# A change to a kernel

A Trainium2 kernel in Tile for eight cores. Each change is traced through the code before it is run; then its result is given, and at the end why.

## The reference

~~~python
import jax, jax.numpy as jnp
from jax import lax
import numpy as np
D_MODEL = 1024
BATCH = 1
SEQ = 1024
DEPTH = 1
HGRN_WIDTH = D_MODEL
HGRN_HEADS = 8
HGRN_EXPAND = HGRN_WIDTH // HGRN_HEADS
HGRN_HEAD_V = HGRN_WIDTH // HGRN_HEADS
HGRN_FDIM = HGRN_HEADS * HGRN_EXPAND
GLA_HEADS = 4
GLA_KEY = D_MODEL // 2
GLA_VAL = D_MODEL
GLA_HEAD_K = GLA_KEY // GLA_HEADS
GLA_HEAD_V = GLA_VAL // GLA_HEADS
GLA_GATE_RANK = 16
GLA_GATE_TAU = 16.0
N_BRANCH = 2
CHUNK = 64
EPS = 1e-6
F_FLOOR = 1e-20
IN_SPLITS = (HGRN_FDIM, HGRN_FDIM, HGRN_WIDTH, HGRN_WIDTH,
             GLA_KEY, GLA_KEY, GLA_VAL, GLA_VAL,
             GLA_GATE_RANK,
             N_BRANCH * D_MODEL)
D_IN = sum(IN_SPLITS)
IN_OFFSETS = tuple(int(v) for v in np.cumsum(IN_SPLITS)[:-1])
kernel_name = "hybrid_hgrn2_gla_adaln"
def rms_norm(x, w):
    xf = x.astype(jnp.float32)
    y = xf * lax.rsqrt(jnp.mean(xf * xf, axis=-1, keepdims=True) + EPS)
    return (y * w.astype(jnp.float32)).astype(x.dtype)
def chunked_gated_linear_attention(q, k, v, log_a, scale):
    B, T, H, K = q.shape
    V = v.shape[-1]
    n = T // CHUNK
    f32 = jnp.float32
    def to_chunks(t):
        return t.astype(f32).reshape(B, n, CHUNK, H, t.shape[-1]).transpose(1, 0, 3, 2, 4)
    qc, kc, vc, gc = to_chunks(q * scale), to_chunks(k), to_chunks(v), to_chunks(log_a)
    causal = jnp.tril(jnp.ones((CHUNK, CHUNK), dtype=bool))[:, :, None]
    def step(S, inp):
        qi, ki, vi, gi = inp
        b = jnp.cumsum(gi, axis=2)
        o_inter = jnp.einsum('bhck,bhkv->bhcv', qi * jnp.exp(b), S)
        diff = b[:, :, :, None, :] - b[:, :, None, :, :]
        decay = jnp.where(causal, jnp.exp(jnp.minimum(diff, 0.0)), 0.0)
        scores = jnp.einsum('bhtk,bhsk,bhtsk->bhts', qi, ki, decay)
        o_intra = jnp.einsum('bhts,bhsv->bhtv', scores, vi)
        b_last = b[:, :, -1:, :]
        S_new = S * jnp.exp(b_last[:, :, 0, :])[..., None] + jnp.einsum(
            'bhsk,bhsv->bhkv', ki * jnp.exp(b_last - b), vi)
        return S_new, o_inter + o_intra
    S0 = jnp.zeros((B, H, K, V), f32)
    _, o = lax.scan(step, S0, (qc, kc, vc, gc))
    return o.transpose(1, 0, 3, 2, 4).reshape(B, T, H, V).astype(v.dtype)
def hgrn2_branch(hq, hf, hi, hz, lb, norm_w):
    B, T, _ = hq.shape
    q = jax.nn.silu(hq).reshape(B, T, HGRN_HEADS, HGRN_EXPAND)
    fr = hf.astype(jnp.float32).reshape(B, T, HGRN_HEADS, HGRN_EXPAND)
    lb = jnp.clip(lb.astype(jnp.float32), 0.0, 1.0).reshape(HGRN_HEADS, HGRN_EXPAND)
    f = lb + (1.0 - lb) * jax.nn.sigmoid(fr)
    log_f = jnp.log(jnp.maximum(f, F_FLOOR))
    k = (1.0 - lb) * jax.nn.sigmoid(-fr)
    v = hi.reshape(B, T, HGRN_HEADS, HGRN_HEAD_V)
    o = chunked_gated_linear_attention(q, k, v, log_f, 1.0)
    o = rms_norm(o.reshape(B, T, HGRN_WIDTH), norm_w)
    return o * jax.nn.silu(hz)
def gla_branch(gq, gk, gv, gz, ga, alpha_w, alpha_b, norm_w):
    B, T, _ = gq.shape
    q = gq.reshape(B, T, GLA_HEADS, GLA_HEAD_K)
    k = gk.reshape(B, T, GLA_HEADS, GLA_HEAD_K)
    v = gv.reshape(B, T, GLA_HEADS, GLA_HEAD_V)
    log_a = jax.nn.log_sigmoid((ga @ alpha_w + alpha_b).astype(jnp.float32)) / GLA_GATE_TAU
    log_a = log_a.reshape(B, T, GLA_HEADS, GLA_HEAD_K)
    o = chunked_gated_linear_attention(q, k, v, log_a, GLA_HEAD_K ** -0.5)
    o = rms_norm(o, norm_w)
    return o.reshape(B, T, GLA_VAL) * jax.nn.silu(gz)
def setup_float32(seed: int = 0) -> dict:
    key = jax.random.key(0)
    ks = jax.random.split(key, 16)
    f32 = jnp.float32
    nrm = lambda k, shape, s: jax.random.normal(k, shape, f32) * s
    return {
        "x": nrm(ks[0], (BATCH, SEQ, D_MODEL), 1.0),
        "c": nrm(ks[1], (BATCH, D_MODEL), 1.0),
        "ada_w": nrm(ks[2], (DEPTH, D_MODEL, 3 * D_MODEL), 0.5 * D_MODEL ** -0.5),
        "ada_b": nrm(ks[3], (DEPTH, 3 * D_MODEL), 0.01),
        "norm_w": 1.0 + nrm(ks[4], (DEPTH, D_MODEL), 0.02),
        "w_in": nrm(ks[5], (DEPTH, D_MODEL, D_IN), D_MODEL ** -0.5),
        "hgrn_lb_logits": nrm(ks[6], (DEPTH, HGRN_FDIM), 0.5),
        "hgrn_norm_w": 1.0 + nrm(ks[7], (DEPTH, HGRN_WIDTH), 0.02),
        "gla_alpha_w": nrm(ks[8], (DEPTH, GLA_GATE_RANK, GLA_KEY), GLA_GATE_RANK ** -0.5),
        "gla_alpha_b": nrm(ks[9], (DEPTH, GLA_KEY), 0.1),
        "gla_norm_w": 1.0 + nrm(ks[10], (DEPTH, GLA_HEAD_V), 0.02),
        "w_branch": nrm(ks[11], (DEPTH, N_BRANCH, HGRN_WIDTH, D_MODEL), HGRN_WIDTH ** -0.5),
        "w_out": nrm(ks[12], (DEPTH, D_MODEL, D_MODEL), D_MODEL ** -0.5),
        "final_norm_w": 1.0 + nrm(ks[13], (D_MODEL,), 0.02),
    }
def reference_float32(x, c, ada_w, ada_b, norm_w, w_in, hgrn_lb_logits, hgrn_norm_w, gla_alpha_w,
              gla_alpha_b, gla_norm_w, w_branch, w_out, final_norm_w):
    B, T, _ = x.shape
    c_act = jax.nn.silu(c)
    p = jax.nn.softmax(hgrn_lb_logits.astype(jnp.float32), axis=0)
    lb_all = jnp.cumsum(p, axis=0) - p[0:1]
    for l in range(DEPTH):
        mod = c_act @ ada_w[l] + ada_b[l]
        shift, scale, gate = jnp.split(mod, 3, axis=-1)
        h = rms_norm(x, norm_w[l]) * (1.0 + scale[:, None, :]) + shift[:, None, :]
        proj = h @ w_in[l]
        hq, hf, hi, hz, gq, gk, gv, gz, ga, mg = jnp.split(proj, IN_OFFSETS, axis=-1)
        y_h = hgrn2_branch(hq, hf, hi, hz, lb_all[l], hgrn_norm_w[l])
        y_g = gla_branch(gq, gk, gv, gz, ga, gla_alpha_w[l], gla_alpha_b[l], gla_norm_w[l])
        u_h = y_h @ w_branch[l, 0]
        u_g = y_g @ w_branch[l, 1]
        mg = jax.nn.sigmoid(mg.reshape(B, T, N_BRANCH, D_MODEL))
        merged = mg[:, :, 0] * u_h + mg[:, :, 1] * u_g
        x = x + gate[:, None, :] * (merged @ w_out[l])
    return rms_norm(x, final_norm_w)
_drawn_inputs = setup_float32
def setup_float32(seed=0):
    import zlib
    import numpy as np
    out = dict(_drawn_inputs(seed))
    spreads = {}
    factors = {'ada_b': 8.0,
     'norm_w': 8.0,
     'hgrn_norm_w': 8.0,
     'gla_alpha_b': 8.0,
     'gla_norm_w': 8.0,
     'final_norm_w': 2.741}
    for name, (base, spread) in spreads.items():
        noise = np.random.default_rng([zlib.crc32(name.encode()), seed]).standard_normal(out[name].shape)
        drawn = base * np.exp(spread * noise) if base else spread * noise
        out[name] = __import__('jax').numpy.asarray(drawn.astype(out[name].dtype))
    for name, factor in factors.items():
        out[name] = (out[name] * factor).astype(out[name].dtype)
    return out
def setup_inputs():
    return {k: jnp.asarray(v).astype(jnp.bfloat16) for k, v in setup_float32(0).items()}
def reference(**inputs):
    out = reference_float32(**{k: v.astype(jnp.float32) for k, v in inputs.items()})
    return jax.tree.map(lambda v: v.astype(jnp.bfloat16), out)
~~~

## The kernel

This version passes the check below. Parts that the changes do not touch are left out, as marked.

~~~python
import numpy as np
import ml_dtypes
import concourse.bass as bass
from concourse import mybir
A = mybir.AluOpType
F = mybir.ActivationFunctionType
BF = mybir.dt.bfloat16
F32 = mybir.dt.float32
U16 = mybir.dt.uint16
I32 = mybir.dt.int32
EPS = 1e-6
F_FLOOR = 1e-20
# ... lines 13 to 32 left out
def kernel(tc, ins, outs):
# ... lines 34 to 41 left out
    for n in MASKED:
        m = (s // (2 * n) == t // (2 * n)) & (s % (2 * n) < n) & (t % (2 * n) >= n)
        masks.append(np.broadcast_to(m[:, None, :], (128, 4, 32)))
# ... lines 45 to 49 left out
    ident_d = nc.inline_tensor(ident_np, name="c_ident")
    masks_d = nc.inline_tensor(masks_np, name="c_masks")
    dmask_d = nc.inline_tensor(dmask_np, name="c_dmask")
    pair_d = nc.inline_tensor(pair_np, name="c_pair")
    with (
        tc.manual_schedule(engines={mybir.EngineType.SP}),
        tc.sbuf_pool(name="c", bufs=1) as cp,
        tc.sbuf_pool(name="w", bufs=2) as wp,
        tc.sbuf_pool(name="ov", bufs=1) as ovp,
        tc.psum_pool(name="mm", bufs=4) as mmp,
        tc.psum_pool(name="at", bufs=4) as atp,
    ):
        pid = nc.sync.partition_id()
        head = nc.sync.snap(pid >> 1)
        def ov(shape, name, kb):
            return ovp.tile(shape, BF, name=name, offset=kb * 1024)
        def after(dma, ins_, cls=mybir.DependencyClass.Sync):
            tc.add_manual_dep(
                dma.ins, ins_.ins.name, mybir.DependencyInfo(cls, mybir.DependencyReason.DATA), reason="order"
            )
        cvec = cp.tile([128, 8], BF, name="cvec")
        nc.sync.dma_start(out=cvec[:], in_=ins["c"][0].rearrange("(p k) -> p k", k=8))
        adab = cp.tile([128, 3], BF, name="adab")
        nc.gpsimd.dma_start(out=adab[:], in_=ins["ada_b"][0].rearrange("(j p) -> p j", p=128))
        ident = cp.tile([128, 128], BF, name="ident")
        nc.gpsimd.dma_start(out=ident[:], in_=ident_d[:])
        normw = cp.tile([128, 8], BF, name="normw")
        nc.gpsimd.dma_start(out=normw[:], in_=ins["norm_w"][0].rearrange("(k p) -> p k", p=128))
        alpha_b = cp.tile([128, 1], BF, name="alpha_b")
        nc.gpsimd.dma_start(out=alpha_b[:], in_=ins["gla_alpha_b"][0].rearrange("(p o) -> p o", o=1))
        hnw = cp.tile([128, 1], BF, name="hnw")
        nc.gpsimd.dma_start(out=hnw[:], in_=ins["hgrn_norm_w"][0].rearrange("(p o) -> p o", o=1))
        gnw = cp.tile([128, 1], BF, name="gnw")
        nc.gpsimd.dma_start(out=gnw[:], in_=ins["gla_norm_w"][0].rearrange("(p o) -> p o", o=1))
        w_in_v = w_in.rearrange("(k p) d -> p k d", p=128)
        xv = x.rearrange("(j p) d -> j p d", p=128)
        xt = []
        def load_x(j):
            xj = ov([128, 1024], f"x{j}", 16 + 2 * j)
            xt.append(xj)
            return nc.sync.dma_start(out=xj[:], in_=xv[j])
# ... lines 91 to 104 stand in the diff
        nc.vector.memset(w_ga[:], 0.0)
        alpha_w = cp.tile([128, 128], BF, name="alpha_w")
        nc.vector.memset(alpha_w[:], 0.0)
        mod = cp.tile([128, 8, 3], F32, name="mod")
        rcvs = {
            (br, h): cp.tile([128, 8, 2, 64], BF, name=f"rcv{br}{h}") for br in range(2) for h in range(2)
        }
        exch = tc.collective(
            replica_groups=GROUPS, shared_outs=[mod[:]] + [t[:] for t in rcvs.values()], sems=5
        )
        cc = exch.__enter__()
        csg = cp.tile([128, 8], F32, name="csg")
        nc.scalar.activation(csg[:], cvec[:], F.Sigmoid)
        csil = cp.tile([128, 8], BF, name="csil")
        nc.vector.tensor_tensor(out=csil[:], in0=csg[:], in1=cvec[:], op=A.mult)
        mps = mmp.tile([128, 512], F32, name="mps", tag="mm")
        for j in range(3):
            for k in range(8):
                nc.tensor.matmul(
                    mps[:, j : j + 1], lhsT=ada[:, k, 128 * j : 128 * j + 128], rhs=csil[:, k : k + 1],
                    start=(k == 0), stop=(k == 7),
                )
        mymod = cp.tile([128, 3], F32, name="mymod")
        mm_i = nc.vector.tensor_tensor(out=mymod[:], in0=mps[:, 0:3], in1=adab[:], op=A.add)
        inc = cc.remote_dma_broadcast_einops(mod[:], mymod[:], remote_sem=cc.sems[4], repeat="R p f -> S p R f")
        cc.wait_inc(cc.sems[4], inc, acquire=[mod[:]])
# ... lines 131 to 137 stand in the diff
            after(nc.gpsimd.dma_start(**kw), mm_i)
        for g in range(4):
            late_dma(out=alpha_w[32 * g : 32 * g + 16, :], in_=ins["gla_alpha_w"][0])
        masks_t = cp.tile([128, 5, 4, 32], U16, name="masks_t")
        late_dma(out=masks_t[:], in_=masks_d[:])
        dmask = cp.tile([128, 4, 32], BF, name="dmask")
        late_dma(out=dmask[:], in_=dmask_d[:])
        w_v = ov([128, 8, 256], "w_v", 4)
        nc.sync.dma_start(out=w_v[:, :, 0:128], in_=w_in_v[:, :, bass.ds(2048 + pid * 128, 128)])
        nc.sync.dma_start(out=w_v[:, :, 128:256], in_=w_in_v[:, :, bass.ds(5120 + pid * 128, 128)])
        w_gk, _ = load_w("gk", 4608 + head * 128, 8)
        w_gq, _ = load_w("gq", 4096 + head * 128, 10)
        w_hz, _ = load_w("hz", 3072 + pid * 128, 12)
        w_gz, _ = load_w("gz", 6144 + pid * 128, 14)
        pair = cp.tile([128, 128], F32, name="pair")
        late_dma(out=pair[:], in_=pair_d[:])
        fnw = cp.tile([128, 512], BF, name="fnw")
        fw = ins["final_norm_w"]
        for hh in range(2):
            late_dma(
                out=fnw[64 * hh : 64 * hh + 64, :],
                in_=fw[512 * hh : 512 * hh + 512].unsqueeze(0).to_broadcast([64, 512]),
            )
        wb = cp.tile([128, 2, 8, 1024], BF, name="wb")
        def load_wb(br):
            for k2 in range(4):
                nc.sync.dma_start(
                    out=wb[:, br, 2 * k2 : 2 * k2 + 2],
# ... lines 166 to 194 stand in the diff
        hT = cp.tile([128, 8, 1024], BF, name="hT")
        gsc = cp.tile([128, 8], F32, name="gsc")
        shf = cp.tile([128, 8], F32, name="shf")
        gatc = cp.tile([128, 8], BF, name="gatc")
        modv = mod[:].rearrange("p a b -> p (a b)")
        def norm(h):
            for jj in range(4):
                j = 4 * h + jj
                if jj % 2 == 0:
                    sq = ov([128, 1024], f"sqa{j}", 38)
                    nc.scalar.activation(sq[:], xt[j][:], F.Square, accum_out=ssx[:, j : j + 1])
                else:
                    sq = ov([128, 1024], f"sqd{j}", 40)
                    nc.vector.scalar_tensor_tensor(
                        out=sq[:], in0=xt[j][:], scalar=1.0, in1=xt[j][:], op0=A.mult, op1=A.mult,
                        accum_out=ssx[:, j : j + 1],
                    )
            sl = slice(4 * h, 4 * h + 4)
            rsqrt(rx[:, sl], ssx[:, sl], 4, 1.0 / 1024)
            for jj in range(4):
                j = 4 * h + jj
                nc.vector.tensor_scalar(
                    out=xt[j][:], in0=xt[j][:], scalar1=rx[:, j : j + 1], scalar2=None, op0=A.mult
                )
        def transp(h):
            for k2 in range(4):
                tp = atp.tile([128, 2, 512], BF, name="tp", tag="at")
                for kk in range(2):
                    k = 2 * k2 + kk
                    for jj in range(4):
                        nc.tensor.transpose(
                            tp[:, kk, 128 * jj : 128 * jj + 128], xt[4 * h + jj][:, 128 * k : 128 * k + 128], ident[:]
                        )
                for kk in range(2):
                    k = 2 * k2 + kk
                    dst = hT[:, k, 512 * h : 512 * h + 512]
                    if kk == 0:
                        nc.vector.tensor_scalar(
                            out=dst, in0=tp[:, kk], scalar1=gsc[:, k : k + 1], scalar2=shf[:, k : k + 1],
                            op0=A.mult, op1=A.add,
                        )
                    else:
                        nc.scalar.activation(
                            dst, tp[:, kk], F.Identity, scale=gsc[:, k : k + 1], bias=shf[:, k : k + 1]
                        )
        norm(0)
        nc.vector.scalar_tensor_tensor(out=gsc[:], in0=modv[:, 8:16], scalar=1.0, in1=normw[:], op0=A.add, op1=A.mult)
        nc.vector.tensor_copy(out=shf[:], in_=modv[:, 0:8])
        transp(0)
        def proj(wt, h):
            ps = mmp.tile([128, 512], F32, name="pj", tag="mm")
            for k in range(8):
                nc.tensor.matmul(
                    ps[:], lhsT=wt[:, k, :], rhs=hT[:, k, 512 * h : 512 * h + 512],
                    start=(k == 0), stop=(k == 7),
                )
            return ps
        def ct(ps):
            return ps[:].rearrange("p (c t) -> p c t", c=4)
        def tcv(ap):
            return ap.rearrange("p t c -> p c t")
        V = cp.tile([128, 8, 256], BF, name="V")
        def hgrn_in(h):
            tot = wp.tile([128, 256, 4], F32, name="toth", tag="tot", bufs=3)
            k1 = wp.tile([128, 128, 4], BF, name="k1h", tag="k1", bufs=3)
            ps = proj(w_hf, h)
            nc.scalar.activation(tcv(tot[:, 0:128, :]), ct(ps), F.Sigmoid)
            nc.scalar.activation(tcv(k1[:]), ct(ps), F.Sigmoid, scale=-1.0)
            nc.vector.tensor_scalar(
                out=tot[:, 0:128, :], in0=tot[:, 0:128, :], scalar1=F_FLOOR, scalar2=None, op0=A.max
            )
            ps = proj(w_hq, h)
            sg = wp.tile([128, 512], BF, name="sg", tag="sg")
            nc.scalar.activation(sg[:], ps[:], F.Sigmoid)
            q0 = wp.tile([128, 128, 4], BF, name="q0h", tag="q0", bufs=3)
            nc.vector.tensor_tensor(out=tcv(q0[:]), in0=ct(ps), in1=sg[:].rearrange("p (c t) -> p c t", c=4), op=A.mult)
            return tot, q0, k1
        def gla_dec():
            tots = []
            for h in range(2):
                gps = atp.tile([128, 512], F32, name="gaps", tag="at")
                for kk in range(2):
                    for g in range(4):
                        k = 2 * g + kk
                        nc.tensor.matmul(
                            gps[32 * g : 32 * g + 32, :], lhsT=w_ga[:, k, :], rhs=hT[:, k, 512 * h : 512 * h + 512],
                            start=(kk == 0), stop=(kk == 1), skip_group_check=True,
                        )
                ga = wp.tile([128, 512], BF, name="ga", tag="sg")
                nc.vector.tensor_copy(out=ga[:], in_=gps[:])
                ps = mmp.tile([128, 512], F32, name="alp", tag="mm")
                nc.tensor.matmul(ps[:], lhsT=alpha_w[:], rhs=ga[:], start=True, stop=True)
                tot = wp.tile([128, 256, 4], F32, name="totg", tag="tot", bufs=3)
                nc.scalar.activation(tcv(tot[:, 0:128, :]), ct(ps), F.Softplus, scale=-1.0, bias=nalpha[:])
                tots.append(tot)
            for tot in tots:
                nc.scalar.activation(tot[:, 0:128, :], tot[:, 0:128, :], F.Exp, scale=-1.0 / 16.0)
            return tots
        def gla_qk(h):
            ps = proj(w_gk, h)
            k1 = wp.tile([128, 128, 4], BF, name="k1g", tag="k1", bufs=3)
            nc.scalar.activation(tcv(k1[:]), ct(ps), F.Copy)
            ps = proj(w_gq, h)
            q0 = wp.tile([128, 128, 4], BF, name="q0g", tag="q0", bufs=3)
            nc.scalar.activation(tcv(q0[:]), ct(ps), F.Copy, scale=128.0 ** -0.5)
            return q0, k1
        def vproj(h):
            for jj in range(2):
                ps = mmp.tile([128, 2, 256], F32, name="vps", tag="mm")
                for b in range(2):
                    tb = 4 * h + 2 * jj + b
                    for k in range(8):
                        nc.tensor.matmul(
                            ps[:, b, :], lhsT=hT[:, k, 128 * tb : 128 * tb + 128], rhs=w_v[:, k, :],
                            start=(k == 0), stop=(k == 7), skip_group_check=True,
                        )
                tb = 4 * h + 2 * jj
                nc.scalar.activation(V[:, tb : tb + 2, :], ps[:], F.Copy)
# ... lines 313 to 319 stand in the diff
            )
            return sz
        NPAIR = 127
        tq = [cp.tile([128, NPAIR, 2, 4], BF, name=f"tq{i}") for i in range(2)]
        tk = [cp.tile([128, NPAIR, 2, 4], BF, name=f"tk{i}") for i in range(2)]
        asb = [cp.tile([128, 4, 128], BF, name=f"asb{i}") for i in range(2)]
        for i in range(2):
            for j in (
                nc.gpsimd.memset(tq[i][:, :, 0, :], 1.0),
                nc.gpsimd.memset(tk[i][:, :, 1, :], 1.0),
                nc.gpsimd.memset(asb[i][:], 0.0),
# ... lines 331 to 342 stand in the diff
            nc.scalar.activation(tk[br][:, :, 0, :], tv[:, :, 1, :], F.Copy)
            nc.scalar.activation(tq[br][:, :, 1, :], tv[:, :, 0, :], F.Copy)
            qs, ks = {}, {1: k1}
            q1 = wp.tile([128, 128, 4], BF, name="q1", tag="q1")
            nc.vector.tensor_tensor(out=q1[:], in0=q0[:], in1=tot[:, 0:128, :], op=A.mult)
            qs[1] = q1
            for n in LEVELS:
# ... lines 350 to 361 stand in the diff
                        in0=src[:, b0 * n : b1 * n].rearrange("p (b n) c -> p b n c", n=n),
                        in1=mul.unsqueeze(2).to_broadcast([128, b1 - b0, n, 4]),
                        op=A.mult,
                    )
                qs[2 * n], ks[2 * n] = qn, kn
            return dict(tot=tot, q0=q0, k1=k1, qs=qs, ks=ks)
        def att_b(br, h, st):
            q0, k1, qs, ks = st["q0"], st["k1"], st["qs"], st["ks"]
            sc0 = atp.tile([128, 4, 4, 32], F32, name="sc0", tag="at")
            sc1 = atp.tile([128, 3, 4, 32], F32, name="sc1", tag="at")
            plan = [(q0, k1, sc0, 0), (qs[1], ks[1], sc0, 1), (qs[2], ks[2], sc0, 2), (qs[4], ks[4], sc0, 3),
                    (qs[8], ks[8], sc1, 0), (qs[16], ks[16], sc1, 1)]
            for q, k, ps, idx in plan:
                for c in range(4):
                    for i in range(4):
                        nc.tensor.matmul(
                            ps[32 * i : 32 * i + 32, idx, c, :],
                            lhsT=k[:, 32 * i : 32 * i + 32, c], rhs=q[:, 32 * i : 32 * i + 32, c],
                            start=True, stop=True, skip_group_check=True,
                        )
            for c in range(4):
                for i in (0, 2):
                    nc.tensor.matmul(
                        sc1[32 * i : 32 * i + 32, 2, c, :],
                        lhsT=ks[32][:, 32 * i : 32 * i + 32, c], rhs=qs[32][:, 32 * i + 32 : 32 * i + 64, c],
                        start=True, stop=True, skip_group_check=True,
                    )
            sc2 = atp.tile([128, 4, 64], F32, name="sc2", tag="at")
            for c in range(4):
                nc.tensor.matmul(
                    sc2[0:64, c, :], lhsT=ks[64][:, 0:64, c], rhs=qs[64][:, 64:128, c],
                    start=True, stop=True, skip_group_check=True,
                )
            d = wp.tile([128, 4, 32], BF, name="dg", tag="dg")
            nc.vector.tensor_tensor(out=d[:], in0=sc0[:, 0], in1=dmask[:], op=A.mult)
            for li, (ps, idx) in enumerate(((sc0, 1), (sc0, 2), (sc0, 3), (sc1, 0), (sc1, 1))):
                nc.vector.copy_predicated(out=d[:], mask=masks_t[:, li], data=ps[:, idx])
            a = asb[br]
            for i in range(4):
                nc.vector.tensor_copy(
                    out=a[32 * i : 32 * i + 32, :, 32 * i : 32 * i + 32], in_=d[32 * i : 32 * i + 32]
                )
            for i in (0, 2):
                nc.scalar.activation(
                    a[32 * i : 32 * i + 32, :, 32 * i + 32 : 32 * i + 64], sc1[32 * i : 32 * i + 32, 2], F.Copy
                )
            nc.scalar.activation(a[0:64, :, 64:128], sc2[0:64], F.Copy)
            ktp = atp.tile([128, 4, 128], BF, name="ktp", tag="at")
            for c in range(4):
                nc.tensor.transpose(ktp[:, c, :], ks[128][:, :, c], ident[:])
            kt = wp.tile([128, 4, 128], BF, name="kt", tag="kt")
            nc.vector.tensor_copy(out=kt[:], in_=ktp[:])
            st["kt"] = kt
        def att_c(br, h, st, sz):
            tot, qs, kt, a = st["tot"], st["qs"], st["kt"], asb[br]
            u = atp.tile([128, 4, 128], F32, name="u", tag="at")
            vs = slice(128 * br, 128 * br + 128)
            nu = 4 if h == 0 else 3
            for c in range(nu):
                nc.tensor.matmul(
                    u[:, c, :], lhsT=kt[:, c, :], rhs=V[:, 4 * h + c, vs], start=True, stop=True, skip_group_check=True
                )
            sbf = []
            cur = S.get(br)
            if cur is not None:
                sb = wp.tile([128, 128], BF, name="sb", tag=f"sb{br}", bufs=4)
                nc.scalar.activation(sb[:], cur[:], F.Copy)
                sbf.append(sb)
            else:
                sbf.append(None)
            for c in range(nu):
                nxt = wp.tile([128, 128], F32, name="S", tag=f"S{br}", bufs=2)
                if cur is None:
                    nc.vector.tensor_copy(out=nxt[:], in_=u[:, c, :])
                else:
                    nc.vector.scalar_tensor_tensor(
                        out=nxt[:], in0=cur[:], scalar=tot[:, 254, c : c + 1], in1=u[:, c, :], op0=A.mult, op1=A.add
                    )
                cur = nxt
                if c < 3:
                    sb = wp.tile([128, 128], BF, name="sb", tag=f"sb{br}", bufs=4)
                    nc.scalar.activation(sb[:], cur[:], F.Copy)
                    sbf.append(sb)
            S[br] = cur
            o = atp.tile([128, 4, 128], F32, name="o", tag="at")
            for c in range(4):
                nc.tensor.matmul(
                    o[:, c, :], lhsT=V[:, 4 * h + c, vs], rhs=a[:, c, :], start=True, stop=(sbf[c] is None),
                    skip_group_check=True,
                )
                if sbf[c] is not None:
                    nc.tensor.matmul(
                        o[:, c, :], lhsT=sbf[c][:], rhs=qs[128][:, :, c], start=False, stop=True,
                        skip_group_check=True,
                    )
            ov_ = o[:].rearrange("p c t -> p (c t)")
            pay = wp.tile([128, 8, 2, 64], BF, name="pay", tag="pay")
            o2 = wp.tile([128, 512], BF, name="o2", tag="o2")
            nc.scalar.activation(o2[:], ov_, F.Square)
            ssp = atp.tile([128, 512], F32, name="ssp", tag="at")
            nc.tensor.matmul(ssp[:], lhsT=ones[:], rhs=o2[:], start=True, stop=True)
            nc.vector.tensor_tensor(
                out=pay[:, :, 0, :], in0=ov_.rearrange("p (s j) -> p s j", s=8),
                in1=sz[:].rearrange("p (s j) -> p s j", s=8), op=A.mult,
            )
            nc.scalar.activation(pay[:, :, 1, :], ssp[:].rearrange("p (s j) -> p s j", s=8), F.Copy)
            rcv = rcvs[br, h]
            rs = cc.sems[2 * br + h]
            inc = cc.remote_dma_broadcast_einops(
                rcv[:].rearrange("p r f j -> p r (f j)"), pay[:].rearrange("p s f j -> p s (f j)"),
                remote_sem=rs, rearrange="R p S f -> S p R f",
# ... lines 473 to 481 stand in the diff
        load_wb(0)
        xown = []
        for h in range(2):
            xo = cp.tile([128, 512], BF, name=f"xown{h}")
            xs = x[bass.ds(h * 512 + pid * 64, 64), :]
# ... lines 487 to 493 stand in the diff
            for k2 in range(2):
                nc.sync.dma_start(
                    out=wt[:, 4 * k2 : 4 * k2 + 4],
# ... lines 497 to 522 stand in the diff
        wo = ov([128, 8, 1024], "wo", 0)
        for k2 in range(4):
            nc.sync.dma_start(
                out=wo[:, 2 * k2 : 2 * k2 + 2],
                in_=ins["w_out"][0].rearrange("(k p) d -> p k d", p=128)[:, 2 * k2 : 2 * k2 + 2],
            )
        nc.vector.tensor_copy(out=gatc[:], in_=modv[:, 16:24])
        gate = wp.tile([128, 1024], BF, name="gate", tag="tot", bufs=3)
        for hh in range(2):
            gps = mmp.tile([128, 512], F32, name="gps", tag="mm")
            for b in range(4):
                nc.tensor.matmul(
                    gps[:, 128 * b : 128 * b + 128],
                    lhsT=gatc[:, 4 * hh + b : 4 * hh + b + 1].to_broadcast([128, 128]), rhs=ident[:],
                    start=True, stop=True, skip_group_check=True,
                )
# ... lines 539 to 583 stand in the diff
            nc.vector.tensor_tensor(
# ... lines 585 to 625 stand in the diff
            sps = mmp.tile([128, 512], F32, name="sps", tag="mm")
            nc.tensor.matmul(sps[:, 0:1], lhsT=pair[:], rhs=sf[:], start=True, stop=True)
            rf = wp.tile([128, 1], F32, name="rf", tag="rf")
            rsqrt(rf[:], sps[:, 0:1], 1, 1.0 / 1024)
            y = wp.tile([128, 512], BF, name="yf", tag="sg")
            nc.vector.scalar_tensor_tensor(
                out=y[:], in0=ops[:], scalar=rf[:], in1=fnw[:], op0=A.mult, op1=A.mult
            )
            inc = fc.remote_dma_broadcast_einops(fin[:, h], y[:], remote_sem=fc.sems[h], repeat="R p f -> S p R f")
            fc.wait_inc(fc.sems[h], inc, acquire=[fin[:, h]])
# ... lines 636 to 647 stand in the diff
~~~

## The check

Each version is built for the chip and then run in the instruction-level simulator with its race detector on. The run must end, and the outputs must be finite and agree with the reference within bounds. A version can fail by a data race, a semaphore race, a deadlock, NaN or inf, wrong values, a read of memory that it has not written, or a refusal by the build. The simulator fills memory that was never written with NaN and refuses most reads of bytes that still belong to an earlier tile. Tile gives a tile its slot at its first write; tiles of one tag take their slots in the order in which the code first writes them, while other ready work may be reordered; a deadlock over slots is found when the kernel is built. The race detector takes semaphore waits and drains, with what follows from them, as order. Queue order serves between TensorE's matmuls and transposes, except in the row-tile case below; on another engine it does not order a compute instruction's write after an earlier compute instruction's read, whatever the distance. It also counts as data races, when nothing orders them, two engines on one PSUM bank and 32-partition quadrant, reads included; two matmuls from different row tiles of one tiling mode into one bank and quadrant; and two Pool instructions in which different Q7 cores both read or both write the same 16 partitions, the cores being counted from each operand's start partition. A wait on an engine's compute instruction covers its earlier compute instructions. Most reads of SBUF or PSUM bytes last written under another tensor's name are refused, padding included.

## Change 1, to the kernel above

~~~diff
--- before.py
+++ after.py
@@ -91,14 +91,16 @@
         def load_w(name, col, kb):
             wt = ov([128, 8, 128], "w_" + name, kb)
             return wt, nc.sync.dma_start(out=wt[:], in_=w_in_v[:, :, bass.ds(col, 128)])
-        load_x(0)
-        load_x(1)
+        for j in range(4):
+            load_x(j)
         ada = ov([128, 8, 384], "ada", 32)
         nc.sync.dma_start(out=ada[:], in_=ins["ada_w"][0].rearrange("(p k) n -> p k n", k=8))
-        load_x(2)
-        load_x(3)
+        load_x(4)
+        load_x(5)
         ones = cp.tile([128, 128], BF, name="ones")
         nc.vector.memset(ones[:], 1.0)
+        c128 = cp.tile([128, 1], BF, name="c128")
+        nc.vector.memset(c128[:], 1.0 / 128)
         eps = cp.tile([128, 1], F32, name="eps")
         nc.vector.memset(eps[:], EPS)
         w_ga = cp.tile([128, 8, 32], BF, name="w_ga")
@@ -131,7 +133,7 @@
         w_hf, d0 = load_w("hf", 1024 + pid * 128, 0)
         after(d0, mm_i)
         w_hq, _ = load_w("hq", pid * 128, 2)
-        for j in range(4, 8):
+        for j in range(6, 8):
             load_x(j)
         nc.sync.dma_start(out=w_ga[:, :, 0:16], in_=w_in_v[:, :, 7168:7184])
         def late_dma(**kw):
@@ -166,29 +168,20 @@
                     in_=ins["w_branch"][0, br].rearrange("(k p) d -> p k d", p=128)[:, 2 * k2 : 2 * k2 + 2],
                 )
         load_wb(1)
-        nalpha = cp.tile([128, 1], F32, name="nalpha")
-        nc.vector.tensor_scalar(out=nalpha[:], in0=alpha_b[:], scalar1=-1.0, scalar2=None, op0=A.mult)
-        nwf = cp.tile([128, 2], F32, name="nwf")
-        nc.vector.tensor_copy(out=nwf[:, 0:1], in_=hnw[:])
-        nc.vector.tensor_copy(out=nwf[:, 1:2], in_=gnw[:])
         def rsqrt(dst, src, n, inv):
             v = wp.tile([128, n], F32, name="nwv", tag=f"nwv{n}", bufs=1)
             nc.vector.tensor_scalar(out=v[:], in0=src, scalar1=inv, scalar2=EPS, op0=A.mult, op1=A.add)
-            i = wp.tile([128, n], I32, name="nwi", tag=f"nwi{n}", bufs=1)
-            nc.vector.tensor_scalar(
-                out=i[:], in0=v[:].bitcast(I32), scalar1=1, scalar2=None, op0=A.arith_shift_right
-            )
             yi = wp.tile([128, n], I32, name="nwy", tag=f"nwy{n}", bufs=1)
             nc.vector.tensor_scalar(
-                out=yi[:], in0=i[:], scalar1=-1.0, scalar2=float(0x5F3759DF), op0=A.mult, op1=A.add
+                out=yi[:], in0=v[:].bitcast(I32), scalar1=-0.5, scalar2=float(0x5F3759DF), op0=A.mult, op1=A.add
             )
             y = yi[:].bitcast(F32)
             a = wp.tile([128, n], F32, name="nwa", tag=f"nwa{n}", bufs=1)
-            for it in range(3):
+            for it in range(2):
                 nc.vector.tensor_tensor(out=a[:], in0=y, in1=y, op=A.mult)
                 nc.vector.scalar_tensor_tensor(out=a[:], in0=a[:], scalar=-0.5, in1=v[:], op0=A.mult, op1=A.mult)
                 nc.vector.scalar_tensor_tensor(
-                    out=(dst if it == 2 else y), in0=a[:], scalar=1.5, in1=y, op0=A.add, op1=A.mult
+                    out=(dst if it == 1 else y), in0=a[:], scalar=1.5, in1=y, op0=A.add, op1=A.mult
                 )
         ssx = cp.tile([128, 8], F32, name="ssx")
         rx = cp.tile([128, 8], F32, name="rx")
@@ -313,7 +306,7 @@
         def zgate(wt, h, br):
             ps = proj(wt, h)
             sg = wp.tile([128, 512], BF, name="sgz", tag="sg")
-            nc.scalar.activation(sg[:], ps[:], F.Sigmoid)
+            lastsig.append(nc.scalar.activation(sg[:], ps[:], F.Sigmoid))
             sz = wp.tile([128, 512], BF, name=f"sz{br}", tag=f"sz{br}")
             nc.vector.scalar_tensor_tensor(
                 out=sz[:], in0=ps[:], scalar=nwf[:, br : br + 1], in1=sg[:], op0=A.mult, op1=A.mult
@@ -331,12 +324,12 @@
             ):
                 pass
         S = {}
-        def att_a(br, h, tot, q0, k1):
+        def att_a(br, h, tot, q0, k1, pool_heavy):
             for n in LEVELS:
                 o0, nb = _level_off(n), 128 // n
                 o1 = _level_off(2 * n) if n < 64 else 254
                 src = tot[:, o0 : o0 + nb, :].rearrange("p (b two) c -> p b two c", two=2)
-                nc.vector.tensor_tensor(
+                (nc.gpsimd if pool_heavy else nc.vector).tensor_tensor(
                     out=tot[:, o1 : o1 + nb // 2, :], in0=src[:, :, 0, :], in1=src[:, :, 1, :], op=A.mult
                 )
             tv = tot[:, 0:254, :].rearrange("p (b two) c -> p b two c", two=2)
@@ -350,12 +343,14 @@
                 nb, po = 128 // n, _level_off(n) // 2
                 qn = wp.tile([128, 128, 4], BF, name=f"q{2*n}", tag=f"q{2*n}")
                 kn = wp.tile([128, 128, 4], BF, name=f"k{2*n}", tag=f"k{2*n}")
-                hb = nb // 2
+                hb = nb if pool_heavy else nb // 2
                 for eng, src, dst, tt, b0, b1 in (
                     (nc.gpsimd, ks[n], kn, tk, 0, hb),
                     (nc.vector, ks[n], kn, tk, hb, nb),
                     (nc.vector, qs[n], qn, tq, 0, nb),
                 ):
+                    if b0 == b1:
+                        continue
                     mul = tt[br][:, po : po + nb // 2].rearrange("p b two c -> p (b two) c")[:, b0:b1]
                     eng.tensor_tensor(
                         out=dst[:, b0 * n : b1 * n].rearrange("p (b n) c -> p b n c", n=n),
@@ -473,9 +468,29 @@
             )
             cc.wait_inc(rs, inc, acquire=[rcv[:]])
             return rcv
+        lastsig = []
+        def rs_g(rcv_list, sig):
+            ts, rrs = [], []
+            for h, rcv in enumerate(rcv_list):
+                t = wp.tile([128, 4, 64], F32, name="ssg", tag=f"ssg{h}", bufs=1)
+                r2 = rcv[:].rearrange("p (g two) f j -> p g two f j", two=2)
+                nc.vector.tensor_tensor(out=t[:], in0=r2[:, :, 0, 1, :], in1=r2[:, :, 1, 1, :], op=A.add)
+                ln = nc.scalar.activation(t[:], t[:], F.Ln, scale=1.0 / 256, bias=eps[:])
+                after(ln, sig, mybir.DependencyClass.NoSync)
+                ts.append(t)
+            for h, t in enumerate(ts):
+                r = wp.tile([128, 4, 64], BF, name="rrg", tag=f"rrg{h}", bufs=1)
+                lastsig.append(nc.scalar.activation(r[:], t[:], F.Exp, scale=-0.5))
+                rrs.append(r)
+            return rrs
         hin0 = hgrn_in(0)
         norm(1)
         transp(1)
+        nalpha = cp.tile([128, 1], F32, name="nalpha")
+        nc.gpsimd.tensor_scalar(out=nalpha[:], in0=alpha_b[:], scalar1=-1.0, scalar2=None, op0=A.mult)
+        nwf = cp.tile([128, 2], F32, name="nwf")
+        nc.gpsimd.tensor_copy(out=nwf[:, 0:1], in_=hnw[:])
+        nc.gpsimd.tensor_copy(out=nwf[:, 1:2], in_=gnw[:])
         hown = cp.tile([128, 8, 2, 64], BF, name="hown")
         for h in range(2):
             nc.sync.dma_start(out=hown[:, :, h, :], in_=hT[:, :, bass.ds(h * 512 + pid * 64, 64)])
@@ -487,7 +502,7 @@
             for hh in range(2):
                 nc.sync.dma_start(out=xo[64 * hh : 64 * hh + 64, :], in_=xs[:, 512 * hh : 512 * hh + 512])
             xown.append(xo)
-        mgs = cp.tile([128, 16, 2, 64], BF, name="mgs")
+        mgs = cp.tile([128, 2, 2, 512], BF, name="mgs")
         w_mg = []
         for q in range(4):
             wt = ov([128, 8, 512], f"w_mg{q}", 16 + 8 * q)
@@ -497,26 +512,27 @@
                     in_=w_in_v[:, 4 * k2 : 4 * k2 + 4, 7184 + 512 * q : 7184 + 512 * q + 512],
                 )
             w_mg.append(wt)
-        stH0 = att_a(0, 0, *hin0)
+        stH0 = att_a(0, 0, *hin0, False)
         totg = gla_dec()
         q0, k1 = gla_qk(0)
         vproj(0)
         att_b(0, 0, stH0)
-        stG0 = att_a(1, 0, totg[0], q0, k1)
+        stG0 = att_a(1, 0, totg[0], q0, k1, True)
         szh0 = zgate(w_hz, 0, 0)
         rH0 = att_c(0, 0, stH0, szh0)
         szg0 = zgate(w_gz, 0, 1)
         q0, k1 = gla_qk(1)
+        stG1 = att_a(1, 1, totg[1], q0, k1, True)
         att_b(1, 0, stG0)
-        stG1 = att_a(1, 1, totg[1], q0, k1)
         rG0 = att_c(1, 0, stG0, szg0)
         vproj(1)
         hin1 = hgrn_in(1)
         att_b(1, 1, stG1)
-        stH1 = att_a(0, 1, *hin1)
+        stH1 = att_a(0, 1, *hin1, False)
         szg1 = zgate(w_gz, 1, 1)
         rG1 = att_c(1, 1, stG1, szg1)
         szh1 = zgate(w_hz, 1, 0)
+        rsg = rs_g([rG0, rG1], lastsig[-1])
         att_b(0, 1, stH1)
         rH1 = att_c(0, 1, stH1, szh1)
         exch.__exit__(None, None, None)
@@ -539,45 +555,22 @@
             nc.scalar.activation(gate[:, 512 * hh : 512 * hh + 512], gps[:], F.Copy)
         for k in range(8):
             nc.gpsimd.tensor_tensor(out=wo[:, k], in0=wo[:, k], in1=gate[:], op=A.mult)
-        def mg():
-            for q in range(4):
-                ps = mmp.tile([128, 4, 128], F32, name="mgp", tag="mm")
-                for b in range(4):
-                    for k in range(8):
-                        nc.tensor.matmul(
-                            ps[:, b, :], lhsT=w_mg[q][:, k, 128 * b : 128 * b + 128],
-                            rhs=hown[:, k].rearrange("p a b -> p (a b)"),
-                            start=(k == 0), stop=(k == 7), skip_group_check=True,
-                        )
-                sig = nc.scalar.activation(
-                    mgs[:, 4 * q : 4 * q + 4].rearrange("p b a j -> p b (a j)"), ps[:], F.Sigmoid
-                )
-            return sig
-        fin = hT[:].rearrange("p (h q) (r d) -> p h (q r) d", h=2, r=2)
-        def rs_g(rcv_list, lastsig):
-            ts, rrs = [], []
-            for h, rcv in enumerate(rcv_list):
-                t = wp.tile([128, 4, 64], F32, name="ssg", tag=f"ssg{h}", bufs=1)
-                r2 = rcv[:].rearrange("p (g two) f j -> p g two f j", two=2)
-                nc.vector.tensor_tensor(out=t[:], in0=r2[:, :, 0, 1, :], in1=r2[:, :, 1, 1, :], op=A.add)
-                ln = nc.scalar.activation(t[:], t[:], F.Ln, scale=1.0 / 256, bias=eps[:])
-                after(ln, lastsig, mybir.DependencyClass.NoSync)
-                ts.append(t)
-            for h, t in enumerate(ts):
-                r = wp.tile([128, 4, 64], BF, name="rrg", tag=f"rrg{h}", bufs=1)
-                nc.scalar.activation(r[:], t[:], F.Exp, scale=-0.5)
-                rrs.append(r)
-            return rrs
-        def branch(br, y, half):
-            ps = mmp.tile([128, 4, 64], F32, name="ups", tag="mm")
-            for b in range(4):
-                ob = 4 * half + b
-                for k in range(8):
+        def pair_gemm(lhs, rhs, name):
+            ps = mmp.tile([128, 512], F32, name=name, tag="mm")
+            for k in range(8):
+                for hh in range(2):
                     nc.tensor.matmul(
-                        ps[:, b, :], lhsT=wb[:, br, k, 128 * ob : 128 * ob + 128], rhs=y(k),
+                        ps[64 * hh : 64 * hh + 64, :], lhsT=lhs(k), rhs=rhs(k, hh),
                         start=(k == 0), stop=(k == 7), skip_group_check=True,
                     )
             return ps
+        def mg(br, h):
+            ps = pair_gemm(lambda k: hown[:, k, h, :], lambda k, hh: w_mg[2 * br + hh][:, k, :], "mgp")
+            sig = nc.scalar.activation(mgs[:, br, h, :], ps[:], F.Sigmoid)
+            after(sig, lastsig[-1], mybir.DependencyClass.NoSync)
+        fin = hT[:].rearrange("p (h q) (r d) -> p h (q r) d", h=2, r=2)
+        def branch(br, y):
+            return pair_gemm(y, lambda k, hh: wb[:, br, k, 512 * hh : 512 * hh + 512], "ups")
         def tail_g(h, rcv, rr):
             r2 = rcv[:].rearrange("p (g two) f j -> p g two f j", two=2)
             yg = wp.tile([128, 8, 64], BF, name="yg", tag="yg", bufs=1)
@@ -585,41 +578,53 @@
                 out=yg[:].rearrange("p (g two) j -> p g two j", two=2), in0=r2[:, :, :, 0, :],
                 in1=rr[:].unsqueeze(2).to_broadcast([128, 4, 2, 64]), op=A.mult,
             )
-            m = wp.tile([128, 8, 64], BF, name="mg1", tag="mg1")
-            for half in range(2):
-                ps = branch(1, lambda k: yg[:, k, :], half)
-                sl = slice(4 * half, 4 * half + 4)
-                nc.vector.tensor_tensor(out=m[:, sl], in0=ps[:], in1=mgs[:, 8 + 4 * half : 12 + 4 * half, h, :], op=A.mult)
+            ps = branch(1, lambda k: yg[:, k, :])
+            m = wp.tile([128, 512], BF, name="mg1", tag="mg1")
+            nc.vector.tensor_tensor(out=m[:], in0=ps[:], in1=mgs[:, 1, h, :], op=A.mult)
             return m
-        def tail_h(h, rcv, m1):
-            sh_ = wp.tile([128, 1, 64], F32, name="ssh", tag="ssh", bufs=1)
-            nc.vector.tensor_reduce(
-                out=sh_[:, 0, :], in_=rcv[:, :, 1, :].rearrange("p r j -> p j r"), op=A.add, axis=mybir.AxisListType.X
-            )
-            rr = wp.tile([128, 1, 64], F32, name="rrh", tag="rrh", bufs=1)
-            rsqrt(rr[:, 0, :], sh_[:, 0, :], 64, 1.0 / 1024)
-            mgr = wp.tile([128, 8, 64], BF, name="mgr", tag="mgr", bufs=1)
-            nc.vector.tensor_tensor(
-                out=mgr[:], in0=mgs[:, 0:8, h, :], in1=rr[:].to_broadcast([128, 8, 64]), op=A.mult
-            )
-            ops = mmp.tile([128, 512], F32, name="ops", tag="mm")
-            for hh in range(2):
-                nc.tensor.matmul(
-                    ops[64 * hh : 64 * hh + 64, :], lhsT=ident[:, 64 * hh : 64 * hh + 64], rhs=xown[h][:],
-                    start=True, stop=False, skip_group_check=True,
-                )
-            mt = wp.tile([128, 8, 64], BF, name="mt", tag="mt", bufs=1)
-            for half in range(2):
-                ps = branch(0, lambda k: rcv[:, k, 0, :], half)
-                sl = slice(4 * half, 4 * half + 4)
-                nc.vector.tensor_tensor(out=mt[:, sl], in0=ps[:], in1=mgr[:, sl], op=A.mult)
-                nc.vector.tensor_tensor(out=mt[:, sl], in0=mt[:, sl], in1=m1[:, sl], op=A.add)
-            for k in range(8):
+        def rs_h(rcv):
+            ps = mmp.tile([128, 512], F32, name="shp", tag="mm")
+            for q in range(8):
                 for hh in range(2):
                     nc.tensor.matmul(
-                        ops[64 * hh : 64 * hh + 64, :], lhsT=mt[:, k, :], rhs=wo[:, k, 512 * hh : 512 * hh + 512],
-                        start=False, stop=(k == 7), skip_group_check=True,
+                        ps[64 * hh : 64 * hh + 64, 0:1], lhsT=rcv[:, q, 1, :], rhs=c128[:],
+                        start=(q == 0), stop=(q == 7), skip_group_check=True,
                     )
+            rr = wp.tile([128, 1], F32, name="rrh", tag="rrh")
+            rsqrt(rr[:], ps[:, 0:1], 1, 1.0 / 1024)
+            return rr
+        def tail_h(h, rcv, m1, rr):
+            tps = mmp.tile([128, 4, 128], F32, name="tps", tag="mm")
+            for b in range(4):
+                nc.tensor.matmul(
+                    tps[:, b, :], lhsT=m1[:, 128 * b : 128 * b + 128], rhs=ident[:],
+                    start=True, stop=False, skip_group_check=True,
+                )
+            ops = mmp.tile([128, 512], F32, name="ops", tag="mm")
+            nc.tensor.matmul(ops[:], lhsT=ident[:], rhs=xown[h][:], start=True, stop=False, skip_group_check=True)
+            ps = branch(0, lambda k: rcv[:, k, 0, :])
+            m0 = wp.tile([128, 512], BF, name="mg0", tag="mg0", bufs=1)
+            mt = wp.tile([128, 4, 128], BF, name="mt", tag="mt", bufs=1)
+            for half in range(2):
+                sl = slice(256 * half, 256 * half + 256)
+                nc.vector.scalar_tensor_tensor(
+                    out=m0[:, sl], in0=ps[:, sl], scalar=rr[:], in1=mgs[:, 0, h, sl], op0=A.mult, op1=A.mult
+                )
+            for b in range(4):
+                nc.tensor.matmul(
+                    tps[:, b, :], lhsT=m0[:, 128 * b : 128 * b + 128], rhs=ident[:],
+                    start=False, stop=True, skip_group_check=True,
+                )
+            nc.vector.tensor_copy(out=mt[:, 0:2], in_=tps[:, 0:2])
+            nc.scalar.activation(mt[:, 2:4], tps[:, 2:4], F.Copy)
+            for b in range(4):
+                for kh in range(2):
+                    for hh in range(2):
+                        nc.tensor.matmul(
+                            ops[64 * hh : 64 * hh + 64, :], lhsT=mt[:, b, 64 * kh : 64 * kh + 64],
+                            rhs=wo[:, 4 * kh + b, 512 * hh : 512 * hh + 512],
+                            start=False, stop=(b == 3 and kh == 1), skip_group_check=True,
+                        )
             sq = wp.tile([128, 512], BF, name="sqf", tag="o2")
             sf = wp.tile([128, 1], F32, name="sf", tag="sf")
             nc.scalar.activation(sq[:], ops[:], F.Square, accum_out=sf[:])
@@ -636,12 +641,15 @@
             ov_ = out[0, 512 * h : 512 * h + 512, :].rearrange("(r j) d -> j r d", r=8)
             for hh, eng in ((0, nc.sync), (1, nc.scalar)):
                 eng.dma_start(out=ov_[:, :, 512 * hh : 512 * hh + 512], in_=fin[64 * hh : 64 * hh + 64, h])
-        lastsig = mg()
-        rsg = rs_g([rG0, rG1], lastsig)
+        for br in (1, 0):
+            for h in range(2):
+                mg(br, h)
         fin_x = tc.collective(replica_groups=GROUPS, shared_outs=[fin], sems=2, stream="fin")
         fc = fin_x.__enter__()
+        rrh0 = rs_h(rH0)
         m0 = tail_g(0, rG0, rsg[0])
-        tail_h(0, rH0, m0)
         m1 = tail_g(1, rG1, rsg[1])
-        tail_h(1, rH1, m1)
+        tail_h(0, rH0, m0, rrh0)
+        rrh1 = rs_h(rH1)
+        tail_h(1, rH1, m1, rrh1)
         fin_x.__exit__(None, None, None)
~~~

### Trace

**1. The hunks in order.**
- Loads: x0–x3, then `ada`, then x4 and x5. `c128` [128,1] BF is new.
- `nalpha` and `nwf` move to Pool, after `transp(1)`.
- `rsqrt`: shift folded into a multiply by -0.5, two Newton rounds, `nwi` gone.
- `zgate` appends its sigmoid to `lastsig`.
- `att_a`: `pool_heavy` moves level products and all k products to Pool.
- `rs_g` moves inside the exchange; `att_a(1,1)` now precedes `att_b(1,0)`.
- `mgs` becomes [128,2,2,512]. `pair_gemm` puts two 64-row halves in one bank.
- `rs_h` is new. `tail_h` uses `tps`, `m0`, `mt` and a whole-width start of `ops`. The final calls are reordered.

**2. Loads and overlays.** x4 sits at 16+8=24 KiB and x5 at 26, each 2 KiB, ending at 28. `ada` spans 32 to 38 and the squares lie at 38 and 40. No overlap arises. `xt` is appended in order 0..5, then 6, 7, so `xt[j]` stays right.

**3. The moved constants.** `nalpha` is first read in `gla_dec`, and `nwf` first in `zgate(w_hz, 0, 0)`; both calls stand after the new writes. The Pool operands are SBUF tiles from partition 0, so each Q7 core keeps its own 16 partitions. Tile adds the waits.

**4. rsqrt.** The integer bits of `v` go through fp32 arithmetic, which rounds at about 2^30 to steps near 64 to 128 and barely moves the first guess. Two rounds take a relative error of about 3.4% to about 0.2%, then to roughly 5e-6, well below bf16. `dst if it == 1 else y` writes the destination on the last round.

**5. att_a on Pool.** With `pool_heavy`, `hb = nb`, so the vector entry has b0 = b1 and is skipped. At n=1 Pool covers 0..128; at n=64 it covers 0..2. The `mul` slice has nb entries, as `[:, b0:b1]` needs. All operands are in SBUF and start at partition 0. Level products write `o1` onwards and read from `o0`, disjoint ranges.

**6. Does the moved `att_a(1,1)` lock slots?** Tags q2..q128 have two buffers: H0 takes one, G0 the other, and G1 needs H0's. H0's last reader, `qs[128]` in `att_c(0, 0, stH0, szh0)`, stands earlier. H1 needs G0's, released by `att_c(1, 0, stG0, szg0)`, also earlier. For `tot` with three buffers the order is toth, totg, totg, toth, gate; the fourth waits for H0 as well. `tq[1]` and `tk[1]` are rewritten by G1, but `att_b` does not read them. The new order therefore leaves no cycle.

**7. rs_g before the exit of `exch`.** Its adds read `rcvs[1, h]` inside the exchange. `cc.wait_inc(rs, inc, acquire=[rcv[:]])` in `att_c` acquires those bytes before the read is written. `lastsig[-1]` at that call is the sigmoid of `zgate(w_hz, 1, 0)`, already appended. The later `after(sig, lastsig[-1], ...)` names an Exp, whose inputs do not need `mg`, so no loop forms.

**8. pair_gemm and mg.** hh=0 writes partitions 0–63 and hh=1 writes 64–127 of one bank. The Trainium skill's PSUM page says a starting matmul clears written-bits over the bank times the quadrants written; the halves own quadrants 0–1 and 2–3. At k=0 each clears only its own; at k=3 and k=7 each adds. They are column tiles with full K, not row tiles. `mgs[:, br, h, :]` then has row 64·hh+j, column d, matching `ps`.

**9. rs_h.** `rcv[:, q, 1, :]` holds per-head sums repeated on all 128 partitions, because `ssp` was made with `ones`. Contracting 128 rows with 1/128 restores the sum, and q=0..7 add in fp32. Both halves write column 0, so `ps[:, 0:1]` is fully written. `c128` is memset at the start.

**10. Slots of the tail.** Tag "mm" has four banks. In `tail_h`, `tps`, `ops` and `ups` are live together; `sps` comes when the first and third can be free. `mg1` has two buffers for m0 and m1, and `yg` waits only for its earlier branch. No cycle. SBUF does not grow, since `mgr`, the old `mt`, `ssh` and the 64-wide tiles of `rsqrt` go.

**11. tail_h: the `tps` groups.** `tps` is [128,4,128] F32, 4·128·4 = 2048 bytes: exactly one bank, all four quadrants. The first loop runs

`tps[:, b, :], lhsT=m1[:, 128 * b : 128 * b + 128], rhs=ident[:], start=True, stop=False`

for b = 0, 1, 2, 3. Does a later start harm an earlier, still open group?
- b=0: clears the bank's bits, writes columns 0–127 and sets their bits.
- b=1: clears the whole bank, including bits of 0–127, then writes and sets 128–255.
- b=3: clears all again; afterwards only bits of columns 384–511 are set. The data of b=0..2 remain, with clear bits.

Then the branch matmuls use another bank, and `m0` is made. The second loop has `lhsT=m0[...]`, `start=False, stop=True`:
- b=0: bits clear, so it overwrites the m1 transpose with the m0 transpose.
- b=1 and b=2: likewise.
- b=3: bits set, so it adds.

The same PSUM page warns that two groups open at once in one bank and quadrant cannot both use the start flag, and that no error is raised. `skip_group_check=True` is given on these calls.

**12. Can order rescue it?** A sum would survive only if each later start ran after the earlier block's closing matmul. The starting matmuls need just `m1` and `ident`, are written ahead of the branch, and the closing ones need `m0`, which needs that whole branch plus `rr`. The starts thus run first on TensorE. By contrast, `o` in `att_c` closes each c before starting the next c, so it does not lose a part.

**13. Size of the loss.** `mt[:, 0:2]` and `mt[:, 2:3]` carry only the HGRN share; for 3 of every 4 blocks of 128 features the gated GLA branch vanishes from `merged`. `gla_norm_w` is scaled by 8, so that share is comparable to the rest, and it passes through `w_out` into all outputs. The values stay finite, because overwritten PSUM was written by real matmuls.

**14. Rest of tail_h.** `ops[:]` starts once over 128 partitions, and the later half-row adds find set bits, so it is sound. `mt[:, b, 64·kh:...]` pairs with `wo[:, 4 * kh + b]`, feature 512·kh+128·b+d, which agrees. The Vector and Scalar reads of `tps` share a bank, and Tile serializes a same-bank pair of two engines.

**15. Weighing.** No race, deadlock, space or legality fault came out of the printed lines. The `tps` bits are the one fault, certain for both values of h. The forecast is finite output with the GLA share missing from three quarters of the merged features.

Verdict before the run: it gives wrong values (chance of passing: 5 in 100).

### Result

The version gave wrong values.

~~~text
AssertionError: relative error 6.473299e-01 > 2e-2
assert 0.647329869914742 < 0.02
~~~

## Trying a fix

Step 11 found it: the reported 0.647 against the 2e-2 bound fits `tps`, where the starts for b=1 to 3 clear the bits of earlier open blocks, so `m0` overwrites `m1` in blocks 0 to 2. Only the bank's first matmul may carry `start`, which keeps the early `m1` transposes.

~~~diff
--- before.py
+++ after.py
@@ -599,5 +599,5 @@
                 nc.tensor.matmul(
                     tps[:, b, :], lhsT=m1[:, 128 * b : 128 * b + 128], rhs=ident[:],
-                    start=True, stop=False, skip_group_check=True,
+                    start=(b == 0), stop=False, skip_group_check=True,
                 )
             ops = mmp.tile([128, 512], F32, name="ops", tag="mm")
~~~

Block 0 clears the bits of the whole bank; blocks 1 to 3 find theirs clear, overwrite stale data and set them, so all four `m0` matmuls add. The new risk is order: block 0 must run first. All four need the same `m1` and `ident`, and block 0 takes the slot, so code order should hold. Slots and space stay the same. A second numeric fault is possible, but the layouts of `mgs`, `wo` and `rs_h` agree. Chance of passing: 88 in 100.

The patched version passed the check.

The run confirms that opening `tps` once, at b=0, is enough for this check; the patched version was not run on a chip. The patch cures the fault: the `m0` matmuls now add in all four blocks. It gives up nothing of the change, since the `m1` transposes still precede the branch. It relies on b=0 running first on TensorE. The four matmuls need the same operands and are written in that order, but Tile orders them by nothing beyond the queue. Another way would be to close each block before the next start, as `o` does; the `m1` transposes of blocks 1 to 3 would then no longer precede the branch.

## Why change 1 failed

The rule that decides is the one in the Trainium skill's PSUM page: a start clears written-bits, not data, over the whole bank on the quadrants it writes, and a later matmul without a start overwrites where the bit is clear. Before the change `mt` was summed in SBUF on the Vector engine, so no PSUM sum stayed open across another start in its bank and quadrants. By the same page, measured on trn2, a chip would lose these sums too, without an error; this was not run on a chip.

The trace in hindsight. The forecast was right, by the real cause. Step 11 decided it, with step 12 showing that the starts precede the closing matmuls and step 13 sizing the loss. The patched version passes with only the start flag of the `m1` matmuls changed, so in the simulator the doubts closed in steps 4 to 10 and 14 (two Newton rounds, Pool products, slot order, `rs_g` inside the exchange, paired halves of one bank, `ops`) hold for this check. Step 10's slot reasoning was brief and formed no SBUF total; the build accepted both versions. The trace named no second fault.

To carry over. When a change keeps several accumulation groups open in one PSUM bank and quadrant, check that no matmul with the start flag runs there while an earlier group still has matmuls to add. With the groups on disjoint columns, the flag on only the first matmul issued there is one way; on trn2, zeroing the region first and giving no matmul the flag is another. `skip_group_check=True` is a cue to replay the written-bits by hand.
